# A change to a kernel

A Trainium2 kernel in raw Bass for eight cores. Each change is traced through the code before it is run; then its result is given, and at the end why.

## The inputs

From the reference program:

~~~python
D_MODEL = 2048
BATCH = 4
SEQ = 2048
DEPTH = 2
POOL_WIDTH = D_MODEL // 2
POOL_GROUPS = 4
POOL_GROUP_DIM = POOL_WIDTH // POOL_GROUPS
POOL_WINDOWS = (2, 4, 8, 16)
RWKV_WIDTH = D_MODEL // 2
RWKV_HEAD_DIM = 64
RWKV_HEADS = RWKV_WIDTH // RWKV_HEAD_DIM
DECAY_LORA = 64
AAA_LORA = 64
MV_LORA = 32
RMS_EPS = 1e-6
LNX_EPS = 64e-5
N_SHIFT_COLS = 4 * RWKV_WIDTH + DECAY_LORA + AAA_LORA
N_IN = 2 * POOL_WIDTH + N_SHIFT_COLS + 2 * D_MODEL
def setup_inputs(seed: int = 0) -> dict:
    key = jax.random.key(seed)
    ks = jax.random.split(key, 32)
    f32 = jnp.float32
    nrm = lambda k, shape, s: jax.random.normal(k, shape, f32) * s
    L, Lm = DEPTH, DEPTH - 1
    H, N = RWKV_HEADS, RWKV_HEAD_DIM
    return {
        "x": nrm(ks[0], (BATCH, SEQ, D_MODEL), 1.0),
        "c": nrm(ks[1], (BATCH, D_MODEL), 1.0),
        "w_ada": nrm(ks[2], (L, D_MODEL, 3 * D_MODEL), D_MODEL ** -0.5),
        "b_ada": nrm(ks[3], (L, 3 * D_MODEL), 0.02),
        "g_pre": 1.0 + nrm(ks[4], (L, D_MODEL), 0.05),
        "w_in": nrm(ks[5], (L, D_MODEL, N_IN), D_MODEL ** -0.5),
        "w_pool": nrm(ks[6], (L, POOL_GROUPS, POOL_GROUP_DIM, POOL_GROUP_DIM), POOL_GROUP_DIM ** -0.5),
        "pool_scale": jax.random.uniform(ks[7], (L, POOL_WIDTH), f32, 0.5, 1.5),
        "mu_shift": jax.random.uniform(ks[8], (L, N_SHIFT_COLS), f32, 0.0, 1.0),
        "w_decay_up": nrm(ks[9], (L, DECAY_LORA, RWKV_WIDTH), DECAY_LORA ** -0.5),
        "w0": jax.random.uniform(ks[10], (L, RWKV_WIDTH), f32, -3.0, 1.0),
        "w_aaa_up": nrm(ks[11], (L, AAA_LORA, RWKV_WIDTH), AAA_LORA ** -0.5),
        "a0": nrm(ks[12], (L, RWKV_WIDTH), 0.5),
        "w_mv_down": nrm(ks[13], (Lm, D_MODEL, MV_LORA), D_MODEL ** -0.5),
        "mu_mv": jax.random.uniform(ks[14], (Lm, MV_LORA), f32, 0.0, 1.0),
        "w_mv_up": nrm(ks[15], (Lm, MV_LORA, RWKV_WIDTH), MV_LORA ** -0.5),
        "mv0": nrm(ks[16], (Lm, RWKV_WIDTH), 0.5),
        "k_k": 0.85 + nrm(ks[17], (L, RWKV_WIDTH), 0.05),
        "k_a": 1.0 + nrm(ks[18], (L, RWKV_WIDTH), 0.05),
        "r_k": nrm(ks[19], (L, H, N), 0.1),
        "lnx_g": 1.0 + nrm(ks[20], (L, RWKV_WIDTH), 0.05),
        "lnx_b": nrm(ks[21], (L, RWKV_WIDTH), 0.02),
        "w_br_a": nrm(ks[22], (L, POOL_WIDTH, D_MODEL), POOL_WIDTH ** -0.5),
        "w_br_b": nrm(ks[23], (L, RWKV_WIDTH, D_MODEL), RWKV_WIDTH ** -0.5),
        "w_out": nrm(ks[24], (L, D_MODEL, D_MODEL), D_MODEL ** -0.5),
        "g_post": 1.0 + nrm(ks[25], (L, D_MODEL), 0.05),
    }
~~~

## The kernel

This version passes the check below. Parts that the changes do not touch are left out, as marked.

~~~python
import numpy as np
import concourse.bass as bass
import concourse.mybir as mybir
from concourse.bass_utils import run_bass_kernel_spmd
F32 = mybir.dt.float32
BF16 = mybir.dt.bfloat16
AF = mybir.ActivationFunctionType
ALU = mybir.AluOpType
ENGS = ("pe", "act", "dve", "pool", "sp")
EPOCH = 30000
D = 2048
NT = 2048
NKT = 16
HF = 1024
NIN = 10368
NPROJ = 6272
C0 = float(np.exp(-0.5))
RMS_EPS = 1e-6
LNX_EPS = 64e-5
W = 512
NPR = 8
U0, ZA0, R0, K0, V0, Z0, LO0, GA0 = 0, 1024, 2048, 3072, 4096, 5120, 6144, 6272
CG_PRE, CPSC, CMU, CMU_LO, CMU_MV = 0, 16, 24, 56, 57
CW0, CA0, CMV0, CKK, CKA, CRK, CLG, CLB = 58, 66, 74, 82, 90, 98, 106, 114
CG_POST, CB_ADA = 122, 138
NCOLS = 186
DOMU, DOMU_LO, DOMU_MV = 0, 32, 33
DHW, DHA, DHMV, DKA2, DOKA, DHKK, DNKK, DHPS = 34, 42, 50, 58, 66, 74, 82, 90
NDC = 98
MAGIC = 1597463007.0
class Prog:
# ... lines 32 to 44 left out
    def _sem(self, key):
        if key not in self.sems:
            cm = self.nc.semaphore("s_%s_%s" % (key[0], key[1]))
            h = cm.__enter__()
            self._stack.append(cm)
            self.sems[key] = h
        return self.sems[key]
    def _note(self, waits):
        for (k_, v) in waits:
            if k_ in self.waited:
                self.waited[k_].add(v)
# ... lines 56 to 70 left out
        need = {}
# ... lines 72 to 92 left out
    def _finish(self, tok, eng, reads, writes):
        c = dict(self.seen[eng])
        k, v = tok
        c[k] = v
        self.vc[tok] = c
        for r in reads:
            self.readers.setdefault(r, []).append(tok)
        for w in writes:
            self.last_w[w] = tok
            self.readers[w] = []
# ... lines 103 to 117 left out
    def dma(self, eng, out, in_, semname, reads=(), writes=()):
        if self._defer is not None:
            self._defer.append(("dma", eng, (out, in_, semname), tuple(reads), tuple(writes), (14.0 if semname == "l_dA" else 8.0) if eng == "pool" else 4.0))
            return None
        key = ("dma", semname)
        waits = self._deps(eng, reads, writes, skipkey=key)
        self.dma_cnt[key] = self.dma_cnt.get(key, 0) + 16
        tok = (key, self.dma_cnt[key])
        def fn(e, out=out, in_=in_):
            return e.dma_start(out=out, in_=in_)
        self.q[eng].append((waits, fn, key, 16))
        self._finish(tok, eng, reads, writes)
        return tok
    def ctl(self, kind, arg):
        self._defer.append((kind, arg))
    def merge_streams(self, lists, banks=(), hop=0.12, look=0.1):
        eng_free = {e: 0.0 for e in ENGS}
        kw, kr = {}, {}
# ... lines 136 to 139 left out
        def psk(x):
            return x[:2] in ("pb", "pT")
        def keys(rec):
            rd, wr = [], []
            for r in rec[3]:
                r = r.key if isinstance(r, Hold) else r
                (wr if psk(r) else rd).append(r)
            for w_ in rec[4]:
                wr.append(w_.key if isinstance(w_, Hold) else w_)
            return rd, wr
# ... lines 150 to 227 left out
        return max(eng_free.values())
    def barrier(self, skip=()):
        toks = []
        for e in ENGS:
            if self.cnt[e] > 0:
                toks.append((e, self.cnt[e]))
        for key, val in self.dma_cnt.items():
            if any(key[1].startswith(x) for x in skip):
                continue
            toks.append((key, val))
        for e in ENGS:
            waits = []
            for (k_, v) in toks:
                if e == "pe" and k_ == "pe":
                    continue
                if self.seen[e].get(k_, 0) >= v:
                    continue
                waits.append((k_, v))
                self.seen[e][k_] = v
            if waits:
                self._note(waits)
                self.q[e].append((waits, None, None, 0))
# ... lines 250 to 253 left out
        def semval(k_, v):
            if k_ in rank:
                r = rank[k_][v]
                return self._sem((k_, (r - 1) // EPOCH)), (r - 1) % EPOCH + 1
            return self._sem(k_), v
# ... lines 259 to 276 left out
            def _(e):
                run(e, prog.q["pe"])
            @block.scalar
            def _(e):
                run(e, prog.q["act"])
            @block.vector
            def _(e):
                run(e, prog.q["dve"])
            @block.gpsimd
            def _(e):
                run(e, prog.q["pool"])
            @block.sync
            def _(e):
                run(e, prog.q["sp"])
I32 = mybir.dt.int32
class Hold:
    def __init__(self):
        self.bank = None
    def bind(self, bank):
        self.bank = bank
        self.key = bank[0]
        self.ap = bank[1]
    def v(self, n, fn=None):
        return Lz(self, fn or (lambda a: a[:, 0:n]), n)
class Lz:
    def __init__(self, hold, fn, n):
        self.hold = hold
        self.fn = fn
        self.n = n
def rv(x):
    return x.fn(x.hold.ap) if isinstance(x, Lz) else x
class Arena:
    def __init__(self, ap):
        self.ap = ap
        self.cap = ap.shape[1]
        self.off = 0
    def reset(self, off=0):
        self.off = off
    def take(self, shape, dt):
        n = 1
        for d_ in shape[1:]:
            n *= d_
        units = n * (1 if dt == BF16 else 2)
        units = (units + 15) // 16 * 16
        assert self.off + units <= self.cap, ("arena overflow", self.off, units, self.cap)
        v = self.ap[0:shape[0], self.off:self.off + units]
        self.off += units
        if dt != BF16:
            v = v.bitcast(dt)
        v = v[:, 0:n]
        if len(shape) == 3:
            v = v.rearrange("p (a b) -> p a b", b=shape[2])
        if len(shape) == 4:
            v = v.rearrange("p (a b c) -> p a b c", b=shape[2], c=shape[3])
        return v
class K:
    def __init__(self, nc):
        self.nc = nc
        self.P = Prog(nc)
    def sb(self, name, shape, dt):
        return self.nc.alloc_sbuf_tensor(name, list(shape), dt).ap()
    @staticmethod
    def _n(ap):
        if isinstance(ap, Lz):
            return ap.n
        n = 1
        for d_ in ap.shape[1:]:
            n *= d_
        return n
    def _cd(self, out, eng="dve", mult=1.0):
        n = self._n(out)
        if eng == "act":
            return 0.2 + n / 1200.0
        return 0.165 + n / 960.0 * mult
    def mm(self, out, lhsT, rhs, start, stop, r, w, skip=False):
        self.P.op("pe", lambda e: e.matmul(rv(out), lhsT, rhs, start=start, stop=stop, skip_group_check=skip), r, w,
                  cost=max(64.0, self._n(out)) / 2400.0 * (0.5 if lhsT.shape[0] <= 64 and lhsT.shape[1] <= 64 else 1.0),
                  cls=(lhsT.shape[0] + 63) // 64 * 2 + (lhsT.shape[1] + 63) // 64)
    def tr(self, out, in_, ident, r, w):
        self.P.op("pe", lambda e: e.transpose(rv(out), in_, ident), r, w, cost=0.06, cls=6)
    def act(self, out, in_, func, r, w, bias=None, scale=1.0, accum=None):
        def fn(e):
            kw = {}
            if bias is not None:
                kw["bias"] = bias
            if accum is not None:
                kw["accum_out"] = accum
            return e.activation(out=rv(out), in_=rv(in_), func=func, scale=scale, **kw)
        self.P.op("act", fn, r, w, cost=self._cd(out, "act") + (0.08 if not isinstance(scale, float) else 0.0))
    def tt(self, out, a, b, op, r, w, eng="dve", fast=1.0):
        self.P.op(eng, lambda e: e.tensor_tensor(out=rv(out), in0=rv(a), in1=rv(b), op=op), r, w,
                  cost=self._cd(out, eng, fast))
    def ts1(self, out, a, s, op, r, w, eng="dve", fast=1.0):
        self.P.op(eng, lambda e: e.tensor_single_scalar(out=rv(out), in_=rv(a), scalar=s, op=op), r, w,
                  cost=self._cd(out, eng, fast))
    def ts2(self, out, a, s1, s2, op0, op1, r, w, eng="dve", fast=1.0):
        self.P.op(eng, lambda e: e.tensor_scalar(out=rv(out), in0=rv(a), scalar1=s1, scalar2=s2, op0=op0, op1=op1), r, w,
                  cost=self._cd(out, eng, fast))
    def stt(self, out, a, s, b, op0, op1, r, w, eng="dve"):
        self.P.op(eng, lambda e: e.scalar_tensor_tensor(out=rv(out), in0=rv(a), scalar=s, in1=rv(b), op0=op0, op1=op1),
                  r, w, cost=self._cd(out, eng) + (0.06 if not isinstance(s, float) else 0.0))
    def cp(self, out, in_, r, w, eng="dve", fast=1.0, scale=1.0):
        if eng == "act":
            self.act(out, in_, AF.Copy, r, w, scale=scale)
        else:
            self.P.op(eng, lambda e: e.tensor_copy(out=rv(out), in_=rv(in_)), r, w, cost=self._cd(out, eng, fast))
    def recip(self, out, in_, r, w):
        self.P.op("dve", lambda e: e.reciprocal(out=rv(out), in_=rv(in_)), r, w, cost=self._cd(out, "dve", 6.0))
    def memset(self, ap, val, w, eng="dve"):
        self.P.op(eng, lambda e: e.memset(ap, val), (), w, cost=self._cd(ap, eng, 0.5))
    def scan(self, out, d0, d1, r, w):
        self.P.op("dve", lambda e: e.tensor_tensor_scan(out=out, data0=d0, data1=d1, initial=0.0,
                                                        op0=ALU.mult, op1=ALU.add), r, w, cost=self._cd(out, "dve", 2.0))
    def asel(self, out, in_, pattern, cmp_op, fill, cm, r, w):
        self.P.op("pool", lambda e: e.affine_select(out=out, in_=in_, pattern=pattern, compare_op=cmp_op,
                                                     fill=fill, base=0, channel_multiplier=cm), r, w)
    def dma(self, eng, out, in_, sem, r=(), w=()):
        self.P.dma(eng, out, in_, sem, r, w)
    def newton(self, v, ti, nb, key):
        self.ts1(ti, v.bitcast(I32), 1, ALU.logical_shift_right, [key], [key])
        self.ts2(ti, ti, -1.0, MAGIC, ALU.mult, ALU.add, [key], [key])
        y = ti.bitcast(F32)
        for _ in range(3):
            self.tt(nb, v, y, ALU.mult, [key], [key])
            self.stt(nb, nb, -0.5, y, ALU.mult, ALU.mult, [key], [key])
            self.stt(y, nb, 1.5, y, ALU.add, ALU.mult, [key], [key])
        return y
SCANK = set(("ar", "Wt", "bon", "z2", "DT", "OW", "Hall", "rtp", "bt", "kt", "vb", "kt_tok", "bt_tok", "v_tok", "mRB", "mRK", "mP",
             "mAK", "XAx", "XAa", "ZAz", "ZAa", "f_y", "bxB", "yo0", "yo1", "Hn", "HOW", "vt", "hlB", "n2", "hlE", "cy_k", "cy_v",
             "cy_r", "cy_z", "tmp0", "tmp1", "f_k", "f_v", "f_r", "sg", "S", "tha", "kmod", "Wi", "bxE0", "bxE1", "vfb", "th2"))
STOP = None
NSI = 4 * NPR
ONLY = None
class StopBuild(Exception):
    pass
def build_program():
    nc = bass.Bass("TRN2", target_bir_lowering=False)
    k = K(nc)
    P = k.P
    def din(name, shape, dt=F32):
        return nc.dram_tensor(name, list(shape), dt, kind="ExternalInput").ap()
    x_in = din("x", [NT, D])
    cT_in = din("cT", [128, NKT])
    w_ada = din("w_ada", [2, D, 3 * D])
    w_in = din("w_in", [2, D, NIN])
    w_pool = din("w_pool", [2, 4, 256, 256])
# ... lines 423 to 428 left out
    w_out = din("w_out", [2, D, D])
    cols_in = din("cols", [2, 128, NCOLS])
    msk_in = din("msk", [128, 1])
    cnt2_in = din("cnt2", [128, 16])
    y_out = nc.dram_tensor("y", [HF, D], F32, kind="ExternalOutput").ap()
    sgT = nc.dram_tensor("sgT", [2 * D, NT], BF16, kind="Internal").ap()
    yabT = nc.dram_tensor("yabT", [D, NT], BF16, kind="Internal").ap()
    vfT = nc.dram_tensor("vfT", [1024, NT], F32, kind="Internal").ap()
    xmid = nc.dram_tensor("xmid", [NT, D], F32, kind="Internal").ap()
    ggd = nc.dram_tensor("ggd", [2, 16, 128], F32, kind="Internal").ap()
    cols = [k.sb("cols%d" % l, [128, NCOLS], F32) for l in range(2)]
    dcs = [k.sb("dcs%d" % l, [128, NDC], F32) for l in range(2)]
    modc = [k.sb("modc%d" % l, [128, 48], F32) for l in range(2)]
    gsc = k.sb("gsc", [128, 16], F32)
    cT = k.sb("cTs", [128, NKT], F32)
    thc = k.sb("thc", [128, NKT], F32)
    condT = k.sb("condT", [128, NKT], BF16)
    ident = k.sb("ident", [128, 128], BF16)
    identf = k.sb("identf", [128, 128], F32)
# ... lines 448 to 457 left out
    one16 = k.sb("one16", [128, 16], F32)
    cnt2 = k.sb("cnt2s", [128, 16], F32)
    invc = k.sb("invc", [128, 8, 16], F32)
    msk = k.sb("msks", [128, 1], F32)
    ssq = k.sb("ssq", [128, 64], F32)
    nv = k.sb("nv", [128, 3], F32)
    big = k.sb("big", [128, 102912], BF16)
    TCAP = 102912
    HSZ = 32768
    A = Arena(big)
    pb = [nc.alloc_psum_tensor("pb%d" % i, [128, 512], F32).ap() for i in range(3)]
    pF = nc.alloc_psum_tensor("pF", [128, 1024], F32).ap()
    FA, FB = pF[:, 0:512], pF[:, 512:1024]
    FC = nc.alloc_psum_tensor("pFC", [128, 512], F32).ap()
    BU = nc.alloc_psum_tensor("pBU", [128, 512], F32).ap()
    BY = nc.alloc_psum_tensor("pBY", [128, 512], F32).ap()
    POOLB = [("pb%d" % i, pb[i]) for i in range(3)] + [("pbY", BY)]
    mtmp = A.take([128, 128], F32)
    k.memset(identf, 0.0, ["identf"])
    k.asel(identf, identf, [[-1, 128]], ALU.not_equal, 1.0, 1, ["identf"], ["identf"])
    k.cp(ident, identf, ["identf"], ["ident"])
    for h in range(2):
        hs = slice(h * 64, h * 64 + 64)
        k.cp(idx64[hs, :], identf[hs, hs], ["identf"], ["idx64"])
    for (m, mk_, cmpop, cm, coef) in ((m_su, "m_su", ALU.is_gt, -1, 1), (m_u, "m_u", ALU.is_ge, -1, 1),
                                      (m_sl, "m_sl", ALU.is_gt, 1, -1)):
        k.memset(mtmp, 1.0, ["mtmp"])
        k.asel(mtmp, mtmp, [[coef, 128]], cmpop, 0.0, cm, ["mtmp"], ["mtmp"])
        for h in range(2):
            hs = slice(h * 64, h * 64 + 64)
            k.cp(m[hs, :], mtmp[hs, hs], ["mtmp"], [mk_])
    for (t_, v_, kk) in ((bd1, 1.0, "bd1"), (bdm, -1.0 / 64, "bdm")):
        k.memset(t_, 0.0, [kk])
        k.memset(t_[0:64, 0:64], v_, [kk])
        k.memset(t_[64:128, 64:128], v_, [kk])
    for (t_, v_, kk) in ((sel1, 1.0, "sel1"), (selm, 1.0 / 64, "selm")):
        k.memset(t_, 0.0, [kk])
        k.memset(t_[0:64, 0:1], v_, [kk])
        k.memset(t_[64:128, 1:2], v_, [kk])
    k.memset(smask, 1.0, ["smask"])
    k.memset(smask.rearrange("p (c j) -> p c j", j=64)[:, :, 0:1], 0.0, ["smask"])
    k.memset(ssq, 0.0, ["ssq"])
    k.memset(one16, 1.0, ["one16"])
    k.scan(cnt16, one16, one16, ["one16"], ["cnt16"])
    k.dma("sp", cT, cT_in, "l_c", w=["cT"])
    k.dma("sp", msk, msk_in, "l_msk", w=["msk"])
    k.dma("sp", cnt2, cnt2_in, "l_cnt2", w=["cnt2"])
    for l in range(2):
        k.dma("sp", cols[l], cols_in[l], "l_cols%d" % l, w=["cols%d" % l])
    for g in range(4):
        for i, (c_, ck_) in enumerate(((cnt16, "cnt16"), (cnt2, "cnt2"))):
            k.ts1(invc[:, i * 4 + g, :], c_, float(2 ** (g + 1)), ALU.min, [ck_], ["invc"])
    k.recip(invc, invc, ["invc"], ["invc"])
    k.act(thc, cT, AF.Tanh, ["cT"], ["thc"], scale=0.5)
    k.stt(thc, thc, 1.0, cT, ALU.add, ALU.mult, ["thc", "cT"], ["thc"])
    k.ts1(condT, thc, 0.5, ALU.mult, ["thc"], ["condT"])
    for l in range(2):
        ck, dk = "cols%d" % l, "dcs%d" % l
        k.ts2(dcs[l][:, DOMU:DOMU + 34], cols[l][:, CMU:CMU + 34], -1.0, 1.0, ALU.mult, ALU.add, [ck], [dk])
        k.ts1(dcs[l][:, DHW:DHW + 24], cols[l][:, CW0:CW0 + 24], 0.5, ALU.mult, [ck], [dk])
        k.ts1(dcs[l][:, DKA2:DKA2 + 8], cols[l][:, CKA:CKA + 8], 0.5, ALU.mult, [ck], [dk])
        k.ts2(dcs[l][:, DOKA:DOKA + 8], cols[l][:, CKA:CKA + 8], -0.5, 1.0, ALU.mult, ALU.add, [ck], [dk])
        k.ts1(dcs[l][:, DHKK:DHKK + 8], cols[l][:, CKK:CKK + 8], 0.5, ALU.mult, [ck], [dk])
        k.ts1(dcs[l][:, DNKK:DNKK + 8], cols[l][:, CKK:CKK + 8], -1.0, ALU.mult, [ck], [dk])
        k.ts1(dcs[l][:, DHPS:DHPS + 8], cols[l][:, CPSC:CPSC + 8], 0.5, ALU.mult, [ck], [dk])
    P.barrier()
    def col(l, c):
        return cols[l][:, c:c + 1]
    def dc(l, c):
        return dcs[l][:, c:c + 1]
    def stage_end(tag):
        if STOP == tag:
            P.barrier()
            raise StopBuild()
    def load_cols(dst, src, c0, wd, sem, key):
        v = src.rearrange("(kt p) n -> p kt n", p=128)
        for q4 in range(4):
            k.dma("pool", dst[:, q4 * 4:(q4 + 1) * 4, 0:wd], v[:, q4 * 4:(q4 + 1) * 4, c0:c0 + wd], sem, w=[key])
    def s1_norm(tt_, xs, xk, junk, xnb, xnk):
        k.act(junk, xs, AF.Square, [xk], ["junk", "ssq%d" % (tt_ % 2)], accum=ssq[:, tt_:tt_ + 1])
        nk = "nv"
        k.ts2(nv[:, 0:1], ssq[:, tt_:tt_ + 1], 1.0 / D, RMS_EPS, ALU.mult, ALU.add, ["ssq%d" % (tt_ % 2)], [nk])
        y = k.newton(nv[:, 0:1], nv[:, 1:2].bitcast(I32), nv[:, 2:3], nk)
        k.ts1(xnb, xs, y, ALU.mult, [xk, nk], [xnk], fast=0.5)
    def s1_tr(tt_, xnb, xnk, hT, banks):
        for hf in range(2):
            pk, pt = banks[hf]
            ptb = pt.bitcast(BF16).rearrange("p (f t) -> p f t", t=128)
            for j in range(8):
                ft = hf * 8 + j
                k.tr(ptb[:, j, :], xnb[:, ft * 128:(ft + 1) * 128], ident, [xnk, "ident"], [pk])
            k.cp(hT[:, hf * 8:hf * 8 + 8, tt_ * 128:(tt_ + 1) * 128], ptb[:, 0:8, :], [pk],
                 ["hT%d" % (tt_ // 4)], eng=("act" if hf else "dve"))
    def s1_mod(l, hT, tb):
        for ft in range(NKT):
            v = hT[:, ft, tb * 512:(tb + 1) * 512]
            if ft % 3 == 2:
                k.act(v, v, AF.Identity, ["hT%d" % tb, "gsc", "modc%d" % l], ["hTm%d_%d" % (tb, ft)],
                      bias=modc[l][:, ft:ft + 1], scale=gsc[:, ft:ft + 1])
            else:
                k.ts2(v, v, gsc[:, ft:ft + 1], modc[l][:, ft:ft + 1], ALU.mult, ALU.add,
                      ["hT%d" % tb, "gsc", "modc%d" % l], ["hTm%d_%d" % (tb, ft)], fast=0.5)
    def mk_gsc(l):
        k.stt(gsc, modc[l][:, 16:32], 1.0, cols[l][:, CG_PRE:CG_PRE + 16], ALU.add, ALU.mult,
              ["modc%d" % l, "cols%d" % l], ["gsc"])
    def streams(*fns):
        out = []
        for f in fns:
            P._defer = []
            f()
            out.append(P._defer)
            P._defer = None
        return out
    def phase0(hT, pre):
        A.reset(HSZ)
        NCH = 4
        wch = [A.take([128, 4096], BF16) for _ in range(NCH)]
        xt = [A.take([128, D], F32) for _ in range(3)]
        xnb = [A.take([128, D], BF16) for _ in range(2)]
        junk = A.take([128, D], BF16)
        assert A.off <= TCAP - 7680
        def ldc(kt):
            s_ = kt % NCH
            for hf in range(2):
                k.dma("pool", wch[s_][:, hf * 2048:(hf + 1) * 2048],
                      w_ada[0][kt * 128:(kt + 1) * 128, hf * 2048:(hf + 1) * 2048], "l_wch%d" % s_, w=["wch%d" % s_])
        def adamm():
            for kt in range(NCH):
                ldc(kt)
            for kt in range(NKT):
                s_ = kt % NCH
                for c in range(32):
                    k.mm(BU[:, c:c + 1], wch[s_][:, c * 128:(c + 1) * 128], condT[:, kt:kt + 1], kt == 0 and c == 0,
                         kt == NKT - 1 and c == 31, ["wch%d" % s_, "condT"], ["pbU"])
                if kt + NCH < NKT:
                    ldc(kt + NCH)
            pre()
            k.tt(modc[0][:, 0:32], BU[:, 0:32], cols[0][:, CB_ADA:CB_ADA + 32], ALU.add, ["pbU", "cols0"], ["modc0"])
            mk_gsc(0)
        def xs_():
            for tt_ in range(16):
                s_ = tt_ % 3
                k.dma("sp", xt[s_], x_in[tt_ * 128:(tt_ + 1) * 128, :], "l_xt%d" % s_, w=["xt%d" % s_])
                s1_norm(tt_, xt[s_], "xt%d" % s_, junk, xnb[tt_ % 2], "xnb%d" % (tt_ % 2))
                s1_tr(tt_, xnb[tt_ % 2], "xnb%d" % (tt_ % 2), hT, (("pbFA", FA), ("pbFB", FB)))
        P.merge_streams(streams(adamm, xs_))
        for tb in range(4):
            s1_mod(0, hT, tb)
        P.barrier(("l_pw", "l_dw", "l_lw", "l_wmvd"))
    def main_phase(l, hT, off):
        ck, dk = "cols%d" % l, "dcs%d" % l
        A.reset(off)
        NPW, ND = 4, 3
        top = off + TCAP - HSZ
        A.reset(top - (1024 + 512 + 3 * 2048))
        lw = A.take([128, 1024], BF16)
        wmvd = A.take([128, 16, 32], BF16)
        pw = [A.take([128, 16, 128], BF16) for _ in range(2)]
        dw = [A.take([128, 16, 128], BF16)]
        assert A.off == top
        A.reset(off)
        T = {}
        T["lw2"] = A.take([128, 1024], BF16) if l == 0 else None
# ... lines 621 to 651 left out
        def g_el():
            T["n2"] = A.take([128, 8], F32)
            T["hlE"] = A.take([128, 2, 8], BF16)
            T["cy"] = A.take([128, 4], F32)
            T["tmp"] = [A.take([128, W], F32) for _ in range(2)]
            for nm in ("f_k", "f_v", "f_r", "sg", "S_", "tha", "kmod", "th2"):
                T[nm] = A.take([128, W], F32)
            T["bxE"] = [A.take([128, W], BF16) for _ in range(2)]
            T["vfb"] = A.take([128, W], F32) if l == 1 else None
        def g_fill():
            pw.extend(A.take([128, 16, 128], BF16) for _ in range(NPW - 2))
            dw.extend(A.take([128, 16, 128], BF16) for _ in range(ND - 1))
            T["tw"] = A.take([128, NT], BF16)
            T["dA"] = A.take([128, NT], BF16) if l == 0 else None
# ... lines 666 to 677 left out
        else:
            g_fill()
            g_el()
            g_scan()
        assert A.off <= top - (1024 + 512 + 3 * 2048), (A.off, top)
        ST, NP = T["ST"], [T["NP0"], T["NP1"]]
        (bt, kt_, vb, kt_tok, bt_tok, v_toks, mRBs, mRKs, mAK, XA, ZAs, mM, f_y, bxB, yo, Hn, HOW, vt, hlB) = (
# ... lines 685 to 696 left out
        def isfull(tb):
            return l == 0 or tb >= 2
        def load_pw(i):
            p, nm = seq[i]
            load_cols(pw[i % NPW], w_in[l], wbase[nm] + p * 128, 128, "l_pw%d" % (i % NPW), "pw%d" % (i % NPW))
# ... lines 702 to 704 left out
        def preload():
            load_cols(dw[0], w_in[l], LO0, 128, "l_dw0", "dw0")
            k.dma("pool", lw[0:64, :], w_du[l], "l_lw", w=["lw"])
            if l == 1:
                k.dma("pool", lw[64:128, :], w_au[l], "l_lw", w=["lw"])
            if l == 1:
                k.dma("pool", wmvd, w_mvd[0].rearrange("(kt p) n -> p kt n", p=128), "l_wmvd", w=["wmvd"])
            for i in range(2):
                load_pw(i)
        def hk(tb):
            return "hT%d" % tb
        def shift_evict(H, out, outk, mucol, omcol, cyc, cyk, tb, ti, parts=128):
            ps = slice(0, parts)
            k.act(tmp[ti], H.v(W), AF.Copy, [H, dk], ["tmp%d" % ti], scale=omcol)
            k.stt(out[:, 1:W], H.v(W - 1, lambda a: a[:, 0:W - 1]), mucol, tmp[ti][:, 1:W], ALU.mult, ALU.add,
                  [H, ck, "tmp%d" % ti], [outk])
            k.stt(out[:, 0:1], cyc, mucol, tmp[ti][:, 0:1], ALU.mult, ALU.add, [cyk, ck, "tmp%d" % ti], [outk])
            if tb < 3:
                k.act(cyc, H.v(1, lambda a: a[:, W - 1:W]), AF.Copy, [H, "msk"], [cyk], scale=(msk if tb == 1 else 1.0))
        def bcast_split(v, hl, vk, hk_):
            k.cp(hl[:, 0, :], v, [vk], [hk_])
            k.tt(hl[:, 1, :], v, hl[:, 0, :], ALU.subtract, [vk, hk_], [hk_])
        def bcast_mm(outf, hl, hk_, w):
            for b in range(4):
                for h in range(2):
                    hs_ = slice(h * 64, h * 64 + 64)
                    for q in range(2):
                        j = 2 * b + h
                        k.mm(outf(hs_, b), hl[:, q, j:j + 1].to_broadcast([128, 64]), ident, q == 0, q == 1, [hk_, "ident"], w)
        def prelude():
            if l == 0:
                k.memset(lw[64:128, :], 0.0, ["lwz"])
                k.memset(T["lw2"][0:64, :], 0.0, ["lw2z"])
                k.dma("pool", T["lw2"][64:128, :], w_au[l], "l_lw2", w=["lw2"])
            for i in range(2, NPW):
                load_pw(i)
            if l == 1:
                for q in range(4):
                    k.dma("pool", wmvu[q * 32:(q + 1) * 32, :], w_mvu[0], "l_wmvu", w=["wmvu"])
            k.memset(cy[:, 0:1], 0.0, ["cy_k"])
            for tb in range(4):
                H = Hold()
                P.ctl("alloc", H)
                for kt in range(NKT):
                    k.mm(H.v(W), dw[0][:, kt, :], hT[:, kt, tb * W:(tb + 1) * W], kt == 0, kt == NKT - 1, ["dw0", hk(tb)], [H])
                shift_evict(H, f_r, "f_r", col(l, CMU_LO), dc(l, DOMU_LO), cy[:, 0:1], "cy_k", tb, tb % 2)
                P.ctl("free", H)
                k.act(tw[0:64, tb * W:(tb + 1) * W], f_r[0:64, :], AF.Tanh, ["f_r"], ["tw"])
                k.cp(tw[64:128, tb * W:(tb + 1) * W], f_r[64:128, :], ["f_r"], ["tw"], eng="act")
                P.ctl("mark", "pre%d" % tb)
            if l == 1:
                H, H2 = Hold(), Hold()
                P.ctl("alloc", H)
                P.ctl("alloc", H2)
                k.memset(cy[:, 1:2], 0.0, ["cy_v"])
                for tb in range(4):
                    qs = slice(tb * 32, tb * 32 + 32)
                    for kt in range(NKT):
                        k.mm(H.v(W, lambda a, qs=qs: a[qs, 0:W]), wmvd[:, kt, :], hT[:, kt, tb * W:(tb + 1) * W],
                             kt == 0, kt == NKT - 1, ["wmvd", hk(tb)], [H])
                    if tb > 0:
                        for kt in range(NKT):
                            k.mm(H2.v(1, lambda a, qs=qs: a[qs, 0:1]), wmvd[:, kt, :], hT[:, kt, tb * W - 1:tb * W],
                                 kt == 0, kt == NKT - 1, ["wmvd", hk(tb - 1)], [H2])
                        k.act(cy[qs, 1:2], H2.v(1, lambda a, qs=qs: a[qs, 0:1]), AF.Copy, [H2, "msk"], ["cy_v"],
                              scale=(msk[qs, :] if tb == 2 else 1.0))
                shift_evict(H, mv4, "mv4", col(l, CMU_MV), dc(l, DOMU_MV), cy[:, 1:2], "cy_v", 3, 0)
                P.ctl("free", H)
                P.ctl("free", H2)
        phs = {}
        def sP1():
            gi = 0
            prelude()
            P.ctl("mark", "prel")
            for si in range(NSI):
                p, tb = divmod(si, 4)
                s_ = si % 2
                full = isfull(tb)
                for ni, nm in enumerate(names):
# ... lines 784 to 786 left out
                    if ni < 2 or full:
# ... lines 788 to 790 left out
                        if l == 1 and tb == 2 and ni >= 2:
                            H = Hold()
                            P.ctl("alloc", H)
                            for kt in range(NKT):
                                k.mm(H.v(1), pw[slot][:, kt, :], hT[:, kt, HF - 1:HF], kt == 0, kt == NKT - 1, [wk, hk(1)], [H])
                            k.act(cy[:, ni:ni + 1], H.v(1), AF.Copy, [H, "msk"], ["cy_" + nm], scale=msk)
                            P.ctl("free", H)
                        H = phs.setdefault((si, nm), Hold())
                        P.ctl("alloc", H)
                        for kt in range(NKT):
                            k.mm(H.v(W), pw[slot][:, kt, :], hT[:, kt, tb * W:(tb + 1) * W], kt == 0, kt == NKT - 1,
                                 [wk, hk(tb)], [H])
                        if tb == 3 and wi + NPW < len(seq):
                            load_pw(wi + NPW)
                        P.ctl("mark", "Pm%s%d" % (nm, si))
                    elif tb == 3 and wi + NPW < len(seq):
                        load_pw(wi + NPW)
        def sP2():
            gi = 0
            P.ctl("need", "prel")
            for si in range(NSI):
# ... lines 812 to 814 left out
                for ni, nm in enumerate(names):
                    if tb == 0:
                        k.memset(cy[:, ni:ni + 1], 0.0, ["cy_" + nm])
                    if ni < 2 or full:
                        P.ctl("need", "Pm%s%d" % (nm, si))
                        H = phs.setdefault((si, nm), Hold())
# ... lines 821 to 828 left out
                        P.ctl("free", H)
                        P.ctl("mark", "Pe%d" % gi)
                        gi += 1
                    P.ctl("mark", "P%s%d" % (nm, si))
        def sE1():
            for si in range(NSI):
# ... lines 835 to 845 left out
                def v3(x):
                    return x.rearrange("p (c t) -> p c t", t=64)
                if p == 0:
                    P.ctl("need", "pre3")
                H = Hold()
# ... lines 851 to 857 left out
                H = Hold()
# ... lines 859 to 887 left out
                H = Hold()
# ... lines 889 to 897 left out
        def sE2():
            for si in range(NSI):
# ... lines 900 to 910 left out
                def v3(x):
                    return x.rearrange("p (c t) -> p c t", t=64)
# ... lines 913 to 917 left out
                else:
                    q = slice(tb * 32, tb * 32 + 32)
                    H = Hold()
# ... lines 921 to 938 left out
                if full:
                    if si >= 2:
                        P.ctl("need", "B%d" % (si - 2))
                    H = Hold()
# ... lines 943 to 954 left out
        def un(h, c):
            return h * 4 + c // 2
        def halfs(c):
            return slice((c % 2) * 64, (c % 2) * 64 + 64)
        def hds(h):
            return slice(h * 64, h * 64 + 64)
        Fu = pF.rearrange("p (u x) -> p u x", x=128)
        FKEYS = ["pbFA", "pbFB"]
# ... lines 963 to 979 left out
                def bank(h):
                    return FKEYS[h]
# ... lines 982 to 1113 left out
                    def yv(h, c, Hy=Hy):
                        return Hy.v(64, lambda a: a[hds(h), c * 64:(c + 1) * 64])
# ... lines 1116 to 1131 left out
        def sB2():
            for si in range(NSI):
# ... lines 1134 to 1143 left out
                if full:
# ... lines 1145 to 1157 left out
                    H = Hold()
# ... lines 1159 to 1184 left out
        def dload(i):
            kind, a_, b_ = ditems[i]
            s_ = (i + 1) % ND
            src = w_in[l]
            c0 = {"u": U0 + (2 * a_ + b_) * 128, "z": ZA0 + (2 * a_ + b_) * 128, "g": GA0 + a_ * 128}[kind]
            load_cols(dw[s_], src, c0, 128, "l_dw%d" % s_, "dw%d" % s_)
        dhs = {}
        def dgroups():
            n = 0
            for i, (kind, a_, b_) in enumerate(ditems):
                for tb in tbs:
                    if kind == "u" and l == 1 and tb == 2:
                        yield n, i, kind, a_, b_, tb, "carry"
                        n += 1
                    yield n, i, kind, a_, b_, tb, "main"
                    n += 1
                    if kind == "z":
                        yield n, i, kind, a_, b_, tb, "pool"
                        n += 1
        def sD1():
# ... lines 1205 to 1208 left out
            for n, i, kind, a_, b_, tb, part in dgroups():
                s_ = (i + 1) % ND
                wk = "dw%d" % s_
                tsl = slice(tb * W, (tb + 1) * W)
                if n >= 2:
                    P.ctl("need", "De%d" % (n - 2))
                if kind == "z" and b_ == 0 and tb == tbs[0] and part == "main":
                    k.dma("pool", wpl, w_pool[l, a_].rearrange("(ck p) d -> p ck d", p=128), "l_wpl", w=["wpl"])
                H = dhs.setdefault(n, Hold())
                if part == "pool":
                    P.ctl("need", "Du%d" % a_)
                    P.ctl("alloc", H)
# ... lines 1221 to 1223 left out
                else:
                    sl_, tk, w_ = (tsl, hk(tb), W) if part == "main" else (slice(HF - 16, HF), hk(1), 16)
                    P.ctl("alloc", H)
                    for kt in range(NKT):
                        k.mm(H.v(w_), dw[s_][:, kt, :], hT[:, kt, sl_], kt == 0, kt == NKT - 1, [wk, tk], [H])
                    if part == "main" and tb == 3 and i + ND < len(ditems):
                        dload(i + ND)
                P.ctl("mark", "Dm%d" % n)
        def sD2():
            sti = 0
            for n, i, kind, a_, b_, tb, part in dgroups():
                tsl = slice(tb * W, (tb + 1) * W)
                P.ctl("need", "Dm%d" % n)
                H = dhs.setdefault(n, Hold())
                if kind == "g":
# ... lines 1239 to 1242 left out
                    k.act(st[q], tD, AF.Copy, ["tD"], ["st%d" % q], bias=0.5, scale=0.5)
                    k.dma("sp", sgT[a_ * 128:(a_ + 1) * 128, tsl], st[q], "s_st%d" % q, r=["st%d" % q])
                elif part == "carry":
                    k.act(ub[:, 0:16], H.v(16), AF.Copy, [H, "msk"], ["ub"], scale=msk)
                    P.ctl("free", H)
                elif kind == "u":
# ... lines 1249 to 1251 left out
                    elif not (l == 1 and tb == 2):
                        k.act(ub[:, 0:16], ub[:, W:W + 16], AF.Copy, ["ub", "msk"], ["ub"], scale=(msk if tb == 2 else 1.0))
                    k.cp(ub[:, 16:16 + W], H.v(W), [H], ["ub"], eng="act")
                    P.ctl("free", H)
# ... lines 1256 to 1271 left out
                    if b_ == 1 and tb == 3:
                        P.ctl("mark", "Du%d" % a_)
                elif part == "main":
                    zq = sA[:, 0:W]
# ... lines 1276 to 1278 left out
                else:
# ... lines 1280 to 1283 left out
                    P.ctl("free", H)
                    k.dma("sp", yabT[dt_ * 128:(dt_ + 1) * 128, tsl], st[q], "s_st%d" % q, r=["st%d" % q])
                P.ctl("mark", "De%d" % n)
        def run(pf):
            lists = streams(*(f for i_, f in enumerate((sB1,sF,sB2,sE1,sE2,sP2,sP1,sA_,sD2,sD1)) if ONLY is None or i_ in ONLY))
            def keys(ls):
                o = set()
                for lst in ls:
                    for rec in lst:
                        if rec[0] in ("op", "dma"):
                            o.update(x for x in rec[3] + rec[4] if isinstance(x, str) and x[:2] != "pb" and x[:3] != "PE:")
                return o
            scan_keys = set(x for x in keys(lists[:5]) if x.split("@")[0] in SCANK or x[:2] in ("NP", "mM", "Ha"))
            def sS():
                P.ctl("need", "B%d" % (NSI - 1))
                pf(sorted(scan_keys))
            lists += streams(sS)
            P.merge_streams(lists, POOLB)
            P.barrier(("l_wab", "l_wo"))
        return preload, run
    def s5(l, Yoff, Moff, Woff, hTn, pre_next):
        tbs = range(4) if l == 0 else (2, 3)
        tts = range(16) if l == 0 else range(8, 16)
        xsrc = x_in if l == 0 else xmid
        A.reset(Yoff)
        Y = [A.take([128, 16, 512], BF16) for _ in range(4)]
        mrgT = big[:, Moff:Moff + HSZ].rearrange("p (a b) -> p a b", b=NT)
        A.reset(Woff)
        wab = [A.take([128, 16, 512], BF16) for _ in range(2)]
        wo0 = A.take([128, 16, 512], BF16)
        off2 = A.off
        gga = [A.take([128, 512], BF16) for _ in range(2)]
        ggb = [A.take([128, 512], BF16) for _ in range(2)]
# ... lines 1317 to 1323 left out
        def ld_ab(cgp, xk=()):
            s_ = cgp % 2
            xk = list(xk)
            for q2 in range(2):
                k.dma("pool", wab[s_][:, q2 * 4:q2 * 4 + 4, :], va[:, q2 * 4:q2 * 4 + 4, cgp * 512:(cgp + 1) * 512], "l_wab%d" % s_, w=["wab%d" % s_] + xk)
                k.dma("pool", wab[s_][:, 8 + q2 * 4:12 + q2 * 4, :], vb_[:, q2 * 4:q2 * 4 + 4, cgp * 512:(cgp + 1) * 512], "l_wab%d" % s_, w=["wab%d" % s_] + xk)
        def ld_o(n, dst, key, xk=()):
            for q4 in range(4):
                k.dma("pool", dst[:, q4 * 4:(q4 + 1) * 4, :], vo[:, q4 * 4:(q4 + 1) * 4, n * 512:(n + 1) * 512], "l_wo%d" % n, w=[key] + list(xk))
        def pf(xk):
            ld_ab(0, xk)
            ld_ab(1, xk)
            ld_o(0, wo0, "wo0", xk)
        if pre_next == "pf":
            return pf
        k.tt(ggc, modc[l][:, 32:48], cols[l][:, CG_POST:CG_POST + 16], ALU.mult, ["modc%d" % l, "cols%d" % l], ["ggc"])
        k.mm(BY[0:16, 0:128], ggc, identf, True, True, ["ggc", "identf"], ["pbY"])
        k.cp(ggr, BY[0:16, 0:128], ["pbY"], ["ggr"])
        k.dma("sp", ggd[l], ggr, "s_ggd", r=["ggr"], w=["ggd"])
        for tb in tbs:
            for hf in range(2):
                k.dma("sp", Y[tb][:, hf * 8:hf * 8 + 8, :],
                      yabT[hf * HF:(hf + 1) * HF, tb * W:(tb + 1) * W].rearrange("(kt p) t -> p kt t", p=128),
                      "l_Y%d" % tb, w=["Y%d" % tb])
        wo = [(wo0, "wo0")]
        it = 0
        bks = [("pb0", pb[0]), ("pb1", pb[1]), ("pb2", pb[2]), ("pbFA", FA), ("pbFB", FB), ("pbFC", FC)]
        last = 3
        for cgp in range(4):
            wb = wab[cgp % 2]
            wk = "wab%d" % (cgp % 2)
            for tb in tbs:
                for cb in range(4):
                    c = cgp * 4 + cb
                    i2 = it % 2
                    sl = slice(tb * 512, (tb + 1) * 512)
                    k.dma("sp", gga[i2], sgT[c * 128:(c + 1) * 128, sl], "l_ga%d" % i2, w=["ga%d" % i2])
                    k.dma("sp", ggb[i2], sgT[D + c * 128:D + (c + 1) * 128, sl], "l_gb%d" % i2, w=["gb%d" % i2])
                    ka, pa = bks[(2 * it) % 6]
                    kb, pb_ = bks[(2 * it + 1) % 6]
                    it += 1
                    for kt in range(8):
# ... lines 1366 to 1380 left out
        stage_end("%d:S5a" % l)
        P.barrier()
        A.reset(Yoff + 3 * 8192)
        xt0 = A.take([128, D], F32)
        xt1 = A.take([128, D], F32)
        A.reset(Woff)
        gg = A.take([128, D], F32)
        osb = [A.take([128, D], F32) for _ in range(2)]
        assert A.off <= Woff + 2 * 8192 + 8192
        A.reset(off2)
        xt = [xt0, xt1]
        A.reset(off2)
        xnb = A.take([128, D], BF16)
        junk = A.take([128, 512], F32)
# ... lines 1395 to 1407 left out
        for n_, tt_ in enumerate(tts):
# ... lines 1409 to 1442 left out
    try:
        hT0 = big[:, 0:HSZ].rearrange("p (a b) -> p a b", b=NT)
        MO = TCAP - HSZ
# ... lines 1446 to 1461 left out
_NC_CACHE = {}
def _pack_cols(inp, l):
    c = np.zeros((128, NCOLS), np.float32)
    def put(c0, vec):
        v = np.asarray(vec, np.float32).reshape(-1)
        n = v.shape[0] // 128
        c[:, c0:c0 + n] = v.reshape(n, 128).T
# ... lines 1469 to 1475 left out
    if l >= 1:
        put(CMV0, inp["mv0"][l - 1])
        put(CMU_MV, np.tile(np.asarray(inp["mu_mv"][l - 1], np.float32), 4))
# ... lines 1479 to 1486 left out
def kernel(**inputs):
# ... lines 1488 to 1491 left out
    cols = np.stack([_pack_cols(inp, 0), _pack_cols(inp, 1)], axis=0)
# ... lines 1493 to 1506 left out
    ramp = np.tile(np.arange(1, 17, dtype=np.float32)[None, :], (128, 1))
    for core in range(8):
# ... lines 1509 to 1511 left out
        xb = np.asarray(inp["x"][b], np.float32)
# ... lines 1513 to 1522 left out
~~~

## The check

Each version is built for the chip and then run in the instruction-level simulator with its race detector on. The run must end, and the outputs must be finite and agree with the reference within bounds. A version can fail by a data race, a semaphore race, a deadlock, NaN or inf, wrong values, a read of memory that it has not written, or a refusal by the build. The simulator fills memory that was never written with NaN and refuses most reads of bytes that still belong to an earlier tile. The race detector takes semaphore waits and drains, with what follows from them, as order. Queue order serves between TensorE's matmuls and transposes, except in the row-tile case below; on another engine it does not order a compute instruction's write after an earlier compute instruction's read, whatever the distance. It also counts as data races, when nothing orders them, two engines on one PSUM bank and 32-partition quadrant, reads included; two matmuls from different row tiles of one tiling mode into one bank and quadrant; and two Pool instructions in which different Q7 cores both read or both write the same 16 partitions, the cores being counted from each operand's start partition. A wait on an engine's compute instruction covers its earlier compute instructions. Most reads of SBUF or PSUM bytes last written under another tensor's name are refused, padding included.

## Change 1, to the kernel above

~~~diff
--- before.py
+++ after.py
@@ -472,6 +472,31 @@
     BU = nc.alloc_psum_tensor("pBU", [128, 512], F32).ap()
     BY = nc.alloc_psum_tensor("pBY", [128, 512], F32).ap()
     POOLB = [("pb%d" % i, pb[i]) for i in range(3)] + [("pbY", BY)]
+    NCH, NXT = 4, 8
+    A.reset(HSZ)
+    wch = [A.take([128, 4096], BF16) for _ in range(NCH)]
+    xt = [A.take([128, D], F32) for _ in range(NXT)]
+    xnb0 = [A.take([128, D], BF16) for _ in range(2)]
+    junk0 = A.take([128, D], BF16)
+    assert A.off <= TCAP - 7680 - 256
+    def ldc(kt):
+        s_ = kt % NCH
+        for hf in range(2):
+            k.dma("pool", wch[s_][:, hf * 2048:(hf + 1) * 2048],
+                  w_ada[0][kt * 128:(kt + 1) * 128, hf * 2048:(hf + 1) * 2048], "l_wch%d" % s_, w=["wch%d" % s_])
+    def ldx(tt_):
+        s_ = tt_ % NXT
+        k.dma("sp", xt[s_], x_in[tt_ * 128:(tt_ + 1) * 128, :], "l_xt%d" % s_, w=["xt%d" % s_])
+    k.dma("sp", cT, cT_in, "l_c", w=["cT"])
+    k.dma("sp", msk, msk_in, "l_msk", w=["msk"])
+    k.dma("sp", cnt2, cnt2_in, "l_cnt2", w=["cnt2"])
+    for l in range(2):
+        k.dma("sp", cols[l], cols_in[l], "l_cols%d" % l, w=["cols%d" % l])
+    for i in range(NCH):
+        ldc(i)
+    for i in range(NXT):
+        ldx(i)
+    A.reset(TCAP - 7680 - 256)
     mtmp = A.take([128, 128], F32)
     k.memset(identf, 0.0, ["identf"])
     k.asel(identf, identf, [[-1, 128]], ALU.not_equal, 1.0, 1, ["identf"], ["identf"])
@@ -499,11 +524,6 @@
     k.memset(ssq, 0.0, ["ssq"])
     k.memset(one16, 1.0, ["one16"])
     k.scan(cnt16, one16, one16, ["one16"], ["cnt16"])
-    k.dma("sp", cT, cT_in, "l_c", w=["cT"])
-    k.dma("sp", msk, msk_in, "l_msk", w=["msk"])
-    k.dma("sp", cnt2, cnt2_in, "l_cnt2", w=["cnt2"])
-    for l in range(2):
-        k.dma("sp", cols[l], cols_in[l], "l_cols%d" % l, w=["cols%d" % l])
     for g in range(4):
         for i, (c_, ck_) in enumerate(((cnt16, "cnt16"), (cnt2, "cnt2"))):
             k.ts1(invc[:, i * 4 + g, :], c_, float(2 ** (g + 1)), ALU.min, [ck_], ["invc"])
@@ -520,7 +540,6 @@
         k.ts1(dcs[l][:, DHKK:DHKK + 8], cols[l][:, CKK:CKK + 8], 0.5, ALU.mult, [ck], [dk])
         k.ts1(dcs[l][:, DNKK:DNKK + 8], cols[l][:, CKK:CKK + 8], -1.0, ALU.mult, [ck], [dk])
         k.ts1(dcs[l][:, DHPS:DHPS + 8], cols[l][:, CPSC:CPSC + 8], 0.5, ALU.mult, [ck], [dk])
-    P.barrier()
     def col(l, c):
         return cols[l][:, c:c + 1]
     def dc(l, c):
@@ -569,21 +588,7 @@
             P._defer = None
         return out
     def phase0(hT, pre):
-        A.reset(HSZ)
-        NCH = 4
-        wch = [A.take([128, 4096], BF16) for _ in range(NCH)]
-        xt = [A.take([128, D], F32) for _ in range(3)]
-        xnb = [A.take([128, D], BF16) for _ in range(2)]
-        junk = A.take([128, D], BF16)
-        assert A.off <= TCAP - 7680
-        def ldc(kt):
-            s_ = kt % NCH
-            for hf in range(2):
-                k.dma("pool", wch[s_][:, hf * 2048:(hf + 1) * 2048],
-                      w_ada[0][kt * 128:(kt + 1) * 128, hf * 2048:(hf + 1) * 2048], "l_wch%d" % s_, w=["wch%d" % s_])
         def adamm():
-            for kt in range(NCH):
-                ldc(kt)
             for kt in range(NKT):
                 s_ = kt % NCH
                 for c in range(32):
@@ -594,15 +599,22 @@
             pre()
             k.tt(modc[0][:, 0:32], BU[:, 0:32], cols[0][:, CB_ADA:CB_ADA + 32], ALU.add, ["pbU", "cols0"], ["modc0"])
             mk_gsc(0)
-        def xs_():
+        def xa():
             for tt_ in range(16):
-                s_ = tt_ % 3
-                k.dma("sp", xt[s_], x_in[tt_ * 128:(tt_ + 1) * 128, :], "l_xt%d" % s_, w=["xt%d" % s_])
-                s1_norm(tt_, xt[s_], "xt%d" % s_, junk, xnb[tt_ % 2], "xnb%d" % (tt_ % 2))
-                s1_tr(tt_, xnb[tt_ % 2], "xnb%d" % (tt_ % 2), hT, (("pbFA", FA), ("pbFB", FB)))
-        P.merge_streams(streams(adamm, xs_))
-        for tb in range(4):
-            s1_mod(0, hT, tb)
+                s_ = tt_ % NXT
+                if tt_ >= 2:
+                    P.ctl("need", "xb%d" % (tt_ - 2))
+                s1_norm(tt_, xt[s_], "xt%d" % s_, junk0, xnb0[tt_ % 2], "xnb%d" % (tt_ % 2))
+                if tt_ + NXT < 16:
+                    ldx(tt_ + NXT)
+                P.ctl("mark", "xa%d" % tt_)
+        def xb():
+            bks = ((("pbFA", FA), ("pbFB", FB)), (("pbFC", FC), ("pb0", pb[0])))
+            for tt_ in range(16):
+                P.ctl("need", "xa%d" % tt_)
+                s1_tr(tt_, xnb0[tt_ % 2], "xnb%d" % (tt_ % 2), hT, bks[tt_ % 2])
+                P.ctl("mark", "xb%d" % tt_)
+        P.merge_streams(streams(xb, xa, adamm))
         P.barrier(("l_pw", "l_dw", "l_lw", "l_wmvd"))
     def main_phase(l, hT, off):
         ck, dk = "cols%d" % l, "dcs%d" % l
@@ -743,10 +755,13 @@
                     k.dma("pool", wmvu[q * 32:(q + 1) * 32, :], w_mvu[0], "l_wmvu", w=["wmvu"])
             k.memset(cy[:, 0:1], 0.0, ["cy_k"])
             for tb in range(4):
+                if l == 0:
+                    P.ctl("need", "mod%d" % tb)
                 H = Hold()
                 P.ctl("alloc", H)
                 for kt in range(NKT):
-                    k.mm(H.v(W), dw[0][:, kt, :], hT[:, kt, tb * W:(tb + 1) * W], kt == 0, kt == NKT - 1, ["dw0", hk(tb)], [H])
+                    k.mm(H.v(W), dw[0][:, kt, :], hT[:, kt, tb * W:(tb + 1) * W], kt == 0, kt == NKT - 1,
+                         ["dw0", hk(tb)] + (["hTm%d_%d" % (tb, kt)] if l == 0 else []), [H])
                 shift_evict(H, f_r, "f_r", col(l, CMU_LO), dc(l, DOMU_LO), cy[:, 0:1], "cy_k", tb, tb % 2)
                 P.ctl("free", H)
                 k.act(tw[0:64, tb * W:(tb + 1) * W], f_r[0:64, :], AF.Tanh, ["f_r"], ["tw"])
@@ -1297,6 +1312,12 @@
             def sS():
                 P.ctl("need", "B%d" % (NSI - 1))
                 pf(sorted(scan_keys))
+            def sM():
+                for tb in range(4):
+                    s1_mod(0, hT, tb)
+                    P.ctl("mark", "mod%d" % tb)
+            if l == 0:
+                lists = streams(sM) + lists
             lists += streams(sS)
             P.merge_streams(lists, POOLB)
             P.barrier(("l_wab", "l_wo"))
~~~

### Trace

1. The diff, hunk by hunk:
   - Hunk 1: the phase-0 buffers move ahead of the setup. `wch` has 4 slots, `xt` goes from 3 to 8, and `xnb0` and `junk0` follow. `ldc` and `ldx` become outer functions. The small loads, 4 `wch` loads and 8 `xt` loads are queued first, and `mtmp` moves to `TCAP - 7680 - 256`.
   - Hunk 2: the old small loads after `k.scan(cnt16, ...)` go away.
   - Hunk 3: the `P.barrier()` at the end of setup goes away.
   - Hunks 4 and 5: `xs_` splits into `xa` and `xb` with marks. Transposes alternate FA/FB and FC/pb0. `s1_mod` leaves phase 0.
   - Hunk 6: for l == 0 the prelude needs `mod%d` and reads the `hTm` keys.
   - Hunk 7: a stream `sM` with `s1_mod` goes in front of the layer-0 lists.

2. Space, in bf16 units: 32768 + 4·4096 = 49152; + 8·4096 = 81920; + 2·2048 = 86016; + 2048 = 88064. The limit is 102912 − 7936 = 94976, so the assert holds. `mtmp` takes 256 units, 94976 to 95232, which is exactly `TCAP - 7680`. If layer 0 is built at offset HSZ, as the old assert implies, `lw`, `wmvd`, `pw` and `dw` begin at 95232. Early loads and `mtmp` share no bytes.

3. Do the early loads lack an order with their users? `l_c` writes "cT" and the Tanh reads "cT". `cols%d` is read by the dcs operations under the same key. `cnt2` is read by `k.ts1(invc...)` under "cnt2". `wch%d` is read by the matmuls with that key, and `condT` likewise. Each has one name at writer and reader, so key tracking suffices.

4. Slots in `xa`: tile 0 is in slot 0. After its norm, `ldx(8)` refills slot 0, writing "xt0", whose readers are the ACT Square and the DVE `ts1`. Both are recorded as readers, so the load waits. At tt_=7, `ldx(15)` fills slot 7; at tt_=8 the condition is 16 < 16 and no load follows. All 16 tiles arrive. Each `l_xt` semaphore carries two loads, and the second waits for consumers of the first.

5. Can the marks form a cycle? `xa` tile 2 needs xb0, `xb` tile 0 needs xa0, and xa0 has no need. The last, xa15, needs xb13. There is no cycle.

6. PSUM: tile 0 uses FA and FB, tile 1 FC and pb0, tile 2 FA again. The copy reads the bank's key and the next transpose writes it. In one pair DVE and ACT read different banks, and the ada sums stay in BU. No collision arises there.

7. The removed barrier had every engine wait on every other. Which setup writes are used in phase 0 under another key? `ident` is written and read as "ident". `cols0` matches. `nv` is touched only by DVE, under "nv". That leaves `ssq`.

8. The setup does `k.memset(ssq, 0.0, ["ssq"])`. The default engine in `memset` is "dve", and all 64 columns are written. Phase 0 does `k.act(junk, xs, AF.Square, [xk], ["junk", "ssq%d" % (tt_ % 2)], accum=ssq[:, tt_:tt_ + 1])`. For tt_=0 ACT writes column 0 under key "ssq0". "ssq" and "ssq0" are different strings, and `_finish` stores `last_w[w]` per string. The writer of "ssq" is therefore not what "ssq0" looks up.

9. Might another wait on ACT bring the memset into order? The ACT queue before the first Square, as printed, holds one operation: `k.act(thc, cT, AF.Tanh, ["cT"], ["thc"], scale=0.5)`. It waits on the `l_c` load, and "thc" has no earlier user. The setup copies use the default DVE and the `asel` calls use Pool. The Square reads "xt0", loaded by SP. That load was queued before the memset, into a key with no history, so it waits on nothing from DVE. "junk" has no earlier writer either.

10. Could the merge put an ACT operation with a DVE wait in front? `adamm` issues nothing on ACT. The first ACT copy of `xb` belongs to tile 0 after `need xa0`, so it follows this Square. Hence Square 0 has no DVE wait on any merge order. In time the memset probably ends before the 1 MiB x tile lands, but time is not order. The Trainium skill's architecture overview says that the engines run in parallel and synchronize only through semaphores. DVE's write of `ssq[:, 0]` and ACT's write of the same bytes are unordered.

11. The lines of `_deps`, of `merge_streams` and of the top-level calls are left out in part. No printed line maps "ssq0" to "ssq" or places a barrier before `phase0`.

12. The DVE read of column 0 by `k.ts2(nv[:, 0:1], ssq[:, tt_:tt_ + 1], ...)` has key "ssq0", so it waits for the Square. The unordered pair is the memset and the accumulator write.

13. The moved `s1_mod`: it needs `gsc` and `modc0`, both done before the phase-0 barrier, which stays. `scan_keys` is computed from `lists[:5]` before `sM` is put in front, so the slice is unchanged. The prelude waits for each `hTm` key, and `sP1` sends its projections after it on PE. A later matmul naming only `hT` follows those PE waits in queue order. In `sD1` the opening lines are left out; whether it waits for the prelude is not shown. No verdict is drawn from it.

14. Ranking: the `ssq` pair comes first, at the start of phase 0, and holds on every schedule. Space, slots, banks and marks close. A possible early read of unmodulated `hT` by `sD1` would come later and is unproved. The forecast is a data race between the DVE memset of `ssq` and ACT's first accumulator write.

Verdict before the run: it fails with a data race (chance of passing: 6 in 100).

### Result

The version failed with a data race.

~~~text
RaceCondition: Single-core race (core 0)
WRITE(ssq) without proper synchronization with prior op WRITE(ssq) which is Activation instruction #2, but this WRITE is only synchronized with Activation instructions through #0.
Prior Instruction I-43844 : ACT Activation out=[dt.bfloat16@big_set+86016:[[102912, 128], [1, 2048]], dt.float32@ssq_set:[[64, 128], [1, 1]]] in=[dt.float32@big_set+24576:[[51456, 128], [1, 2048]], 0, 1, 0] func=ActivationFunctionType.Square  update:S[s_act_0]++1
Current Instruction I-50843 : DVE Memset out=[dt.float32@ssq_set:[[64, 128], [1, 64]]] mode=Const constant=0 
~~~

## Trying a fix

Steps 8 to 10 found it: prior Activation #2, the Square into `junk0` at 86016, reading `xt[0]`, meets the current DVE memset of 64 `ssq` columns, ordered only behind ACT #0. The memset must also own `ssq0` and `ssq1`; one line then covers both parities.

~~~diff
--- before.py
+++ after.py
@@ -522,5 +522,5 @@
     k.memset(smask, 1.0, ["smask"])
     k.memset(smask.rearrange("p (c j) -> p c j", j=64)[:, :, 0:1], 0.0, ["smask"])
-    k.memset(ssq, 0.0, ["ssq"])
+    k.memset(ssq, 0.0, ["ssq", "ssq0", "ssq1"])
     k.memset(one16, 1.0, ["one16"])
     k.scan(cnt16, one16, one16, ["one16"], ["cnt16"])
~~~

The first Square of each parity now finds the memset as last writer and waits for DVE; later ones follow through their own key. The memset waits on no Square, so no cycle arises, and no space changes. A hidden second fault remains possible: `sD1` names only `hT`. Its left-out opening likely waits for the prelude, since `dw[0]` is reused by item 2, so that risk weighs little. Chance of passing: 85 in 100.

The patched version passed the check.

The run confirms that giving the memset the keys `ssq0` and `ssq1` closes the reported race, and no second fault showed; the patched version was not run on a chip. The patch cures the fault by adding the missing wait, and gives up no part of the change: only ACT's first Squares wait for this memset. On `sD1`, the forecast guessed at left-out lines. "The memset must also own": registering each Square under "ssq" as well would also have ordered the pair.

## Why change 1 failed

`_finish` stores `last_w[w]` per string, so a writer of "ssq" is not found under "ssq0", whatever bytes the two share. The lookup in `_deps` is left out; the message and the passing patch bear it out. Before the change the setup's `P.barrier()` ordered the pair.

On a chip a late memset could zero sums already accumulated, and the norm would then use a wrong mean square. Whether the timing there ever allows it is not run.

The trace in hindsight. The forecast was right, with the pair the message names. Steps 8 to 10 decided it, and what they say of keys, waits and order holds. Only a side guess about time in step 10 did not: "In time the memset probably ends before the 1 MiB x tile lands"; in the simulator's run the memset came after the Square. The space count of step 2 holds: `junk0` starts at 86016 and ends at 88064, below the limit of 94976. Step 13 left open whether `sD1` reads `hT` early, on left-out lines; the patched version keeps that code and passed the check, which closes it for the check only.

To carry over. When a barrier is removed from a kernel that tracks dependencies by string keys, compare the key of every setup access with the key of each later access to the same bytes, where at least one of the two writes, whole-tensor memsets against per-column accumulator writes above all.
